# A change to a kernel

A Trainium2 kernel in raw Bass. Each change is traced through the code before it is run; then its result is given, and at the end why.

## The inputs

From the reference program:

~~~python
D_MODEL = 1024
BATCH = 1
SEQ = 2048
DEPTH = 1
DEC_BATCH = 8
DEC_SEQ = 4
PAST_LEN = 4096
PAGE_SIZE = 128
HEAD_DIM = 64
D_MIX = D_MODEL
D_CONV = (3 * D_MIX) // 8
N_MEM_HEADS = 4
D_MEMQ = N_MEM_HEADS * HEAD_DIM
D_SWA = D_MIX - D_CONV - D_MEMQ
N_SWA_HEADS = D_SWA // HEAD_DIM
N_SWA_KV = 2
SWA_GROUP = N_SWA_HEADS // N_SWA_KV
D_SWA_KV = N_SWA_KV * HEAD_DIM
N_MEM = 256
CONV_WIDTH = 3
WINDOW = 128
BLOCK = 128
RMS_EPS = 1e-6
NEG_INF = -1e30
SPLIT_SIZES = (D_CONV, D_CONV, D_CONV, D_CONV, D_SWA, D_SWA_KV, D_SWA_KV, D_SWA, D_MEMQ, D_MEMQ)
D_IN = sum(SPLIT_SIZES)
kernel_name = "hymba_conv_swa_sink_alibi_memxattn_step"
_drawn_inputs = setup_inputs
def setup_inputs(seed: int = 0) -> dict:
    key = jax.random.key(seed)
    ks = jax.random.split(key, 20)
    f32 = jnp.float32
    swa_buf = min(WINDOW, PAST_LEN)
    nrm = lambda k, shape, s=1.0: jax.random.normal(k, shape, f32) * s
    return {
        "x_prompt": nrm(ks[0], (BATCH, SEQ, D_MODEL)),
        "x_sample": nrm(ks[1], (DEC_BATCH, DEC_SEQ, D_MODEL)),
        "mem_prompt": nrm(ks[2], (BATCH, N_MEM, D_MODEL)),
        "state_conv": nrm(ks[3], (DEPTH, DEC_BATCH, CONV_WIDTH - 1, D_CONV)),
        "cache_swa_k": nrm(ks[4], (DEPTH, DEC_BATCH, swa_buf, N_SWA_KV, HEAD_DIM)),
        "cache_swa_v": nrm(ks[5], (DEPTH, DEC_BATCH, swa_buf, N_SWA_KV, HEAD_DIM)),
        "cache_mem_k": nrm(ks[6], (DEPTH, DEC_BATCH, N_MEM, N_MEM_HEADS, HEAD_DIM)),
        "cache_mem_v": nrm(ks[7], (DEPTH, DEC_BATCH, N_MEM, N_MEM_HEADS, HEAD_DIM)),
        "pre_norm_g": 1.0 + nrm(ks[8], (DEPTH, D_MODEL), 0.05),
        "post_norm_g": 1.0 + nrm(ks[9], (DEPTH, D_MODEL), 0.05),
        "w_in": nrm(ks[10], (DEPTH, D_MODEL, D_IN), D_MODEL ** -0.5),
        "conv_w": nrm(ks[11], (DEPTH, CONV_WIDTH, D_CONV), CONV_WIDTH ** -0.5),
        "attn_sinks": nrm(ks[12], (DEPTH, N_SWA_HEADS), 0.5),
        "mem_norm_g": 1.0 + nrm(ks[13], (DEPTH, D_MODEL), 0.05),
        "w_mem_k": nrm(ks[14], (DEPTH, D_MODEL, D_MEMQ), D_MODEL ** -0.5),
        "w_mem_v": nrm(ks[15], (DEPTH, D_MODEL, D_MEMQ), D_MODEL ** -0.5),
        "w_out": nrm(ks[16], (DEPTH, D_MIX, D_MODEL), D_MIX ** -0.5),
    }
def setup_inputs(seed=0):
    import zlib
    import numpy as np
    out = dict(_drawn_inputs(seed))
    spreads = {}
    factors = {'attn_sinks': 8.0}
    for name, (base, spread) in spreads.items():
        noise = np.random.default_rng([zlib.crc32(name.encode()), seed]).standard_normal(out[name].shape)
        drawn = base * np.exp(spread * noise) if base else spread * noise
        out[name] = __import__('jax').numpy.asarray(drawn.astype(out[name].dtype))
    for name, factor in factors.items():
        out[name] = (out[name] * factor).astype(out[name].dtype)
    return out
~~~

## The kernel

This version passes the check below. Parts that the changes do not touch are left out, as marked.

~~~python
from contextlib import ExitStack
import concourse.bass as bass
import numpy as np
from concourse import mybir
F32 = mybir.dt.float32
F32R = mybir.dt.float32r
ALU = mybir.AluOpType
ACT = mybir.ActivationFunctionType
AX = mybir.AxisListType
P = 128
D = 1024
KT = D // P
HD = 64
NQ = 4
TP = 512
NBLK = TP // P
NSEQ, ST = 8, 4
NS = NSEQ * ST
GS = 4
TG = GS * ST
NH, NKV, G = 6, 2, 3
MH = 4
NM = 256
# ... lines 24 to 59 left out
def chunks(q):
    return [(0, 256, 0), (256, 256, NS)] if q == 0 else [(0, TP, 0)]
# ... lines 62 to 64 left out
SAMPLE_OUT = 2
def out_blocks(q):
    return NBLK + (q == SAMPLE_OUT)
# ... lines 68 to 97 left out
UNIT, PJ, BEFORE, FREE_ACT, FREE_DVE = {}, {}, {}, {}, {}
def _count():
# ... lines 100 to 105 left out
    for q in range(NQ):
        for name, s in unit_order(q):
# ... lines 108 to 126 left out
            elif name[0] == "O" and name[2] == str(KPS[-1]):
                d += 1
                FREE_DVE[q, name[:2], s] = d
        j += 3
_count()
def last_unit(key):
    return UNIT[(*key, len(subs(*key)) - 1)]
# ... lines 134 to 139 left out
for _q in range(NQ):
    for _j in range(3):
        for _c in range(len(chunks(_q))):
            CONV[_q, _j, _c] = len(CONV) + 1
# ... lines 144 to 155 stand in the diff
STAT = {("a", 0): 0, ("a", 1): 1, ("b", 0): 2, ("b", 1): 3, ("b", 2): 4, ("m", 0): 5, ("m", 1): 6}
for _q in range(1, NQ):
    for _b in range(NBLK):
# ... lines 159 to 164 left out
H_AT = {(q, c, k): (0 if q == 0 else 16 + 8 * (q - 1)) + 8 * c + k + 1
        for q in range(NQ) for c in range(len(chunks(q))) for k in range(KT)}
STAT_TILES = [8, 11, 14, 17]
HALF_OF = [slice(0, HD), slice(HD, P)]
LAST_ROWS = [(b, slice(0, D)) for b in range(NBLK - 1)] + [(NBLK - 1, slice(h * FH, (h + 1) * FH)) for h in range(2)]
def layer(nc, x_prompt, x_sample, mem_rows, xt_d, xts_d, mt_d, weights, state_d, kt_d, cache_v, mkt_d, cache_mv, ck_old,
          cv_old, gains, post_g, post_gs, cw_d, sinks, sink_s_d, xs_q, quarters_d, ident_d, bias_d, seen_d, bias_s_d, y_prompt, y_sample, conv_p, k_p,
          v_p, mk_p, mv_p, conv_s, k_old, k_new, v_old, v_new):
    with ExitStack() as ctx:
        def sb(name, shape, dt=F32):
            return ctx.enter_context(nc.sbuf_tensor(name, shape, dt))
        def at_(name, shape, offset, dt=F32):
            return nc.alloc_sbuf_tensor_at(name, shape, dt, offset=offset)
        def sem(name):
            return ctx.enter_context(nc.semaphore(name))
        def sems(names):
            return [sem(n) for n in names.split()]
        TH = TP + NS
# ... lines 183 to 195 left out
        v_raw = early("v_raw", [P, TH])
# ... lines 197 to 210 left out
        v_sb = sb("v_sb", [P, 1 + NBLK, NKV, HD])
        mk_sb = sb("mk_sb", [P, 2, NM])
        mv_sb = sb("mv_sb", [P, 2, NM])
# ... lines 214 to 222 left out
        o_nat = at_("o_nat", [P, NBLK, D], att_at)
        o_nat_s = at_("o_nat_s", [P, 2 * P], att_at + NBLK * D * 4)
        xs_res = at_("xs_res", [P, 2 * P], att_at + (NBLK + 1) * D * 4)
        assert (NBLK + 2) * D * 4 <= nc.sbuf_base - att_at, nc.sbuf_base - att_at
        first_rows = at_("first_rows", [P, 7, D], att_at)
        assert 7 * D * 4 <= nc.sbuf_base - att_at, nc.sbuf_base - att_at
        x_sq = at_("x_sq", [P, KT, 2 * P], att_at)
        gate_at = nc.sbuf_base
        gate = sb("gate", [P, 5, TP])
        cc_t, c_t, g_t = sb("cc_t", [P, TH]), sb("c_t", [P, TH]), sb("g_t", [P, TH])
        x_t0 = at_("x_t0", [P, KT * 2 * P], gate_at)
        assert KT * 2 * P * 4 <= nc.sbuf_base - gate_at
        res = at_("res", [P, NBLK, D], gate_at)
# ... lines 236 to 244 stand in the diff
        u_s = sb("u_s", [P, 3, NSEQ, 2 + ST])
        tail_s, u_tail = sb("tail_s", [P, 3, NSEQ, 2]), sb("u_tail", [P, 3, 2])
        st_in = sb("st_in", [P, 3, NSEQ, 2])
        cwt = sb("cwt", [P, 3, 3])
        gain = sb("gain", [P, 2, KT])
# ... lines 250 to 254 left out
        ident, ones = sb("ident", [P, P]), sb("ones", [P, P])
# ... lines 256 to 258 left out
        o_sum, mo_sum = sb("o_sum", [P, G, P]), sb("mo_sum", [P, 2 * P])
        kn_t = sb("kn_t", [P, NS])
        vn_t = [sb(f"vn_t{g}", [TG, P]) for g in range(2)]
        q_bd = sb("q_bd", [P, NSEQ, 32])
        mq_bd = sb("mq_bd", [P, NSEQ, 2, 32])
        bias_s = sb("bias_s", [P, P + TG])
# ... lines 265 to 268 left out
        osel, mosel = sb("osel", [P, G, TG]), sb("mosel", [P, 2, TG])
        pj = [ctx.enter_context(nc.psum_tensor(f"pj{i}", [P, 512], F32)) for i in range(3)]
        pa = [ctx.enter_context(nc.psum_tensor(f"pa{i}", [P, 512], F32)) for i in range(5)]
# ... lines 272 to 278 stand in the diff
        cache_loaded = sem("cache_loaded")
        zeroed, w_split = sems("zeroed w_split")
        squares, means, rstds, diags, spread = sems("squares means rstds diags spread")
        x_scaled, h_his, h_ready, m_scaled, m_his, m_ready = sems("x_scaled h_his h_ready m_scaled m_his m_ready")
        proj_done, free_act, free_dve, act_half = sems("proj_done free_act free_dve act_half")
        mv_ready, nat_turned, nat_out, carried = sems("mv_ready nat_turned nat_out carried")
        sw_s, sw_max, sw_exp, sw_p, sw_turned, sw_pt, sw_pv = sems("sw_s sw_max sw_exp sw_p sw_turned sw_pt sw_pv")
        sw_y32, sw_yhi, sw_y = sems("sw_y32 sw_yhi sw_y")
        mm_s, mm_max, mm_exp, mm_p, mm_turned, mm_pt, mm_pv = sems("mm_s mm_max mm_exp mm_p mm_turned mm_pt mm_pv")
        mm_y32, mm_yhi, mm_y = sems("mm_y32 mm_yhi mm_y")
        cv_y32, cv_yhi, cv_y = sems("cv_y32 cv_yhi cv_y")
        ss_done, ss_max, ss_exp, sp_ready, sp_turned, spt_ready, so_done, so_copied, so_turned, so_sel, sy_ready = sems(
            "ss_done ss_max ss_exp sp_ready sp_turned spt_ready so_done so_copied so_turned so_sel sy_ready")
        o_squares, o_means, o_rstds, y_rows = sems("o_squares o_means o_rstds y_rows")
        s_sums, s_mean, s_rstd = sems("s_sums s_mean s_rstd")
        y_stored, last_stored = sems("y_stored last_stored")
        tails, v_stored = sems("tails v_stored")
        dve_step, pool_step = sems("dve_step pool_step")
        def chain(eng, semaphore):
            n = [0]
            def step(ins):
                n[0] += 1
                ins.then_inc(semaphore, 1)
                return n[0]
            def need(token):
                eng.wait_ge(semaphore, token)
            return step, need
        def wait_bank(eng, key):
# ... lines 307 to 309 left out
            elif before is not None:
                eng.wait_ge(free_dve, FREE_DVE[before])
        def wait_used(eng, key):
            if key in FREE_ACT:
                eng.wait_ge(free_act, FREE_ACT[key])
            else:
                eng.wait_ge(free_dve, FREE_DVE[key])
        def wait_gate(eng, key):
            if key[0] == 0:
                eng.wait_ge(gated, HALF[key])
            else:
                eng.wait_ge(free_dve, FREE_DVE[key])
# ... lines 322 to 342 left out
        def _(sp):
# ... lines 344 to 365 left out
            sp.dma_start(x_t[:, at:at + KT * apart].rearrange("p (k t) -> p k t", k=KT)[:, :, 2 * P:2 * P + NS],
                         xts_d).then_inc(xts_loaded, 16)
# ... lines 368 to 381 left out
            for q in range(NQ):
                base, n_in = POS[q, "V0"], len(in_tiles(q))
                for t in range(4, n_in + 8 + 4):
# ... lines 385 to 405 left out
                    if q == NQ - 1 and t == 6:
                        sp.wait_ge(free_act, FREE_ACT[q, "V0", 0])
                        sp.dma_start(v_p, v_raw[:, TP - P:TP]).then_inc(v_stored, 16)
                        sp.wait_ge(free_act, FREE_ACT[q, "K0", 0])
                        sp.dma_start(k_p, k_sb[:, TP:TP + P]).then_inc(last_stored, 16)
# ... lines 411 to 415 left out
                    if q == 0 and t == 14:
# ... lines 417 to 419 left out
                        sp.dma_start(mv_p, mv_sb[:]).then_inc(last_stored, 16)
                        wait_used(sp, (0, "K0", 1))
                        sp.dma_start(v_new, v_raw[:, TP:TH]).then_inc(v_stored, 16)
# ... lines 423 to 429 left out
                    if t == n_in + 3:
                        if q + 1 < NQ:
                            sp.wait_ge(proj_done, last_unit((q, "CB2")))
# ... lines 433 to 448 left out
            for n, (b, cols) in enumerate(LAST_ROWS):
                sp.wait_ge(y_rows, rows_made(NQ - 2) + n + 1)
                a = (NQ - 1) * TP + b * P
                sp.dma_start(y_prompt[0, a:a + P, cols], o_nat[:, b, cols]).then_inc(y_stored, 16)
            sp.wait_ge(y_stored, rows_stored(NQ - 2) + len(LAST_ROWS) * 16)
# ... lines 454 to 457 left out
        def _(pool):
            step, need = chain(pool, pool_step)
# ... lines 460 to 490 left out
            for n in range(3, len(SEQ)):
# ... lines 492 to 500 left out
                if q == SAMPLE_OUT + 1 and name == ROLES[1]:
                    pool.wait_ge(s_mean, 1)
# ... lines 503 to 505 left out
            for b in range(NBLK):
                pool.wait_ge(o_means, NQ + b)
# ... lines 508 to 510 left out
        def _(pe):
            def mm(out, lhsT, rhs, start, stop):
                return pe.matmul(out, lhsT, rhs, start=start, stop=stop)
            def spread_rstd(bank, a, n, ns, count):
                pe.wait_ge(diags, count)
                last = mm(pa[bank][:, 0:n], ones[:], diag[:, a:a + n], True, True)
                if ns:
                    last = mm(pa[bank][:, n:n + ns], ones[0:NS, :], diag[0:NS, TP:TH], True, True)
                last.then_inc(spread, 1)
            def terms(out, wh, wl, ah, al, first, last):
                mm(out, wh, ah, first, False)
                mm(out, wh, al, False, False)
                return mm(out, wl, ah, False, last)
            def sample_sums():
                pe.wait_ge(o_squares, 2 * NBLK * (SAMPLE_OUT + 1) + 2)
# ... lines 526 to 544 stand in the diff
                g = q - 1
                pe.wait_ge(cache_loaded, q * 5 * 16)
                pe.wait_ge(ss_max, 2 * g + 1)
                pe.wait_ge(free_dve, FREE_DVE[q - 1, "O0", out_blocks(q - 1) - 1])
                pe.wait_ge(h_ready, H_AT[q, 0, KT - 1])
                for s in range(GS):
                    mm(pa[3][32 * s:32 * s + 32, 0:P + TG], q_bd[:, g * GS + s, :], kt_s[:, s, :], True, True)
                for s in range(GS):
                    for p in range(2):
                        last = mm(pa[4][32 * s:32 * s + 32, 0:NM], mq_bd[:, g * GS + s, p, :], mkt_s[:, s, p, :],
                                  p == 0, p == 1)
                last.then_inc(ss_done, 1)
            def sample_turn(q):
                pe.wait_ge(sp_ready, q)
                pe.transpose(pa[3][:, 0:P], prob_s[:, 0:P], ident[:])
                pe.transpose(pa[3][0:TG, P:2 * P], prob_s[:, P:P + TG], ident[:])
                for kt in range(2):
                    last = pe.transpose(pa[3][:, (2 + kt) * P:(3 + kt) * P], mprob_s[:, kt * P:(kt + 1) * P], ident[:])
                last.then_inc(sp_turned, 1)
            def sample_values(q):
                pe.wait_ge(spt_ready, q)
                for s in range(GS):
                    r = slice(32 * s, 32 * s + 32)
                    mm(pa[4][r, 0:P], pt_s[:, r], v_c[:, s, :], True, False)
                for s in range(GS):
                    r = slice(32 * s, 32 * s + 32)
                    mm(pa[4][r, 0:P], ptn_s[:, r], vn_t[q - 1][:], False, True)
                for kt in range(2):
                    for s in range(GS):
                        r = slice(32 * s, 32 * s + 32)
                        last = mm(pa[4][r, P:3 * P], mpt_s[:, kt, r], memv_c[:, kt, s, :], kt == 0, kt == 1)
                last.then_inc(so_done, 1)
            def sample_rows_turn(q):
                pe.wait_ge(so_copied, q)
                for n in range(3):
                    last = pe.transpose(pa[3][:, n * P:(n + 1) * P], o_s[:, n * P:(n + 1) * P], ident[:])
                last.then_inc(so_turned, 1)
# ... lines 582 to 588 stand in the diff
                    pe.wait_ge(sw_y32, NBLK * q + i)
                for pair in range(0, NH, 2):
                    for e in range(2):
                        for h in SCORES[pair:pair + 2]:
                            r, place = HALF_OF[h // G], PLACE.index(h)
                            if h == 2 and e == 0:
                                pe.wait_ge(sw_s, NH * (NBLK * q + i) + 1)
                            a, own = (place % 2) * 2 * W + e * HD, i * P + e * HD
                            last = mm(pa[place // 2][HALF_OF[e], a:a + W + HD], q_sb[r, h % G, own:own + HD],
                                      k_sb[r, own:own + W + HD], True, True)
                            if e:
                                last.then_inc(sw_s, 1)
            def swa_turn(q, i):
                for a in range(3):
                    pe.wait_ge(sw_p, 3 * (NBLK * q + i) + a + 1)
                    for e in range(2):
                        last = pe.transpose(pa[a][:, e * P:(e + 1) * P], prob[:, 2 * a + e, 0:P], ident[:])
# ... lines 606 to 611 stand in the diff
                                  pt[:, kv, kt, :, :].rearrange("p a b -> p (a b)"), kt == 0, kt == 1)
                last.then_inc(sw_pv, 1)
            def mem_scores(q, i):
                gr, p = i // 2, i % 2
                wait_used(pe, (q, f"M{p}", len(chunks(q)) - 1))
                if i == 0 and q == 0:
                    pe.wait_ge(mv_ready, 2)
                elif i == 0:
                    pe.wait_ge(free_dve, FREE_DVE[q - 1, "O0", out_blocks(q - 1) - 1])
                    pe.wait_ge(h_ready, H_AT[q, 0, KT - 1])
                    pe.wait_ge(so_sel, min(q, 2))
                else:
                    pe.wait_ge(mm_y32, NBLK * q + i)
                for tb in range(2):
                    for e in range(2):
                        for hh in range(2):
                            at_q = gr * 2 * P + tb * P + e * HD
                            last = mm(pa[3 + hh][HALF_OF[e], tb * NM:(tb + 1) * NM], mq_sb[HALF_OF[hh], p, at_q:at_q + HD],
                                      mk_sb[HALF_OF[hh], p, :], True, True)
                last.then_inc(mm_s, 1)
            def mem_turn(q, i):
                for hh in range(2):
                    pe.wait_ge(mm_p, 2 * (NBLK * q + i) + hh + 1)
                    for kt in range(2):
                        for tb in range(2):
                            last = pe.transpose(pa[3 + hh][:, (2 * kt + tb) * P:(2 * kt + tb + 1) * P],
                                                mprob[:, 2 * hh + tb, kt * P:(kt + 1) * P], ident[:])
                    last.then_inc(mm_turned, 1)
            def mem_values(q, i):
                pe.wait_ge(mm_pt, 2 * (NBLK * q + i + 1))
                p = i % 2
# ... lines 643 to 649 stand in the diff
                n = POS[q, name]
                slot = n % WS
                wh, wl = (t[slot][:].rearrange("p (k f) -> p k f", k=KT) for t in (w_hi, w_lo))
                out = proj_bank(q, name, c)[:, 0:chunks(q)[c][1] + chunks(q)[c][2]]
# ... lines 654 to 666 left out
                last = terms(out, wh[:, k, :], wl[:, k, :], piece(h_hi, q, c, k), piece(h_lo, q, c, k), k == 0,
                             k == KT - 1)
                if k == KT - 1:
                    last.then_inc(proj_done, 1)
            def project(q, name, c, part):
                quarters = 4 // len(chunks(q))
                for k in range(part * KT // quarters, (part + 1) * KT // quarters):
                    project_k(q, name, c, k)
            def project_first(c):
                for at_k in range(KT + max(FIRST_LAGS[c])):
                    if c == 1 and at_k == 5:
                        spread_rstd(3, 0, 256, 0, 1)
                    if c == 0 and 0 < at_k < FIRST_LAGS[0][1]:
                        warm(1)
                    for name, lag in zip(FIRST, FIRST_LAGS[c]):
                        if 0 <= at_k - lag < KT:
                            project_k(0, name, c, at_k - lag)
            def warm(n):
# ... lines 685 to 695 stand in the diff
                slot = n % WS
                if part == 0:
                    wait_split(pe, n)
                if name[:2] == "MK":
                    wh, wl = (t[slot][:].rearrange("p (k f) -> p k f", k=KT) for t in (w_hi, w_lo))
                    if part == 0:
                        wait_bank(pe, (0, name, 0))
                    for k in (2 * part, 2 * part + 1):
                        if name == "MK0":
                            pe.wait_ge(m_ready, k + 1)
                        last = terms(pj[PJ[0, name, 0]][:, 0:NM], wh[:, k, :], wl[:, k, :], m_hi[:, k, :],
                                     m_lo[:, k, :], k == 0, k == KT - 1)
                    if part == 3:
                        last.then_inc(proj_done, 1)
                else:
                    wh, wl = (t[slot][:].rearrange("p (k f) -> p k f", k=4) for t in (w_hi, w_lo))
# ... lines 712 to 718 stand in the diff
                        out = pa[3 + b][:, 0:NM]
                        mm(out, m_hi[:, k, rows], wh[:, kk, :], k == 0, False)
                        mm(out, m_hi[:, k, rows], wl[:, kk, :], False, False)
                        last = mm(out, m_lo[:, k, rows], wh[:, kk, :], False, k == KT - 1)
                    if part == 3 or (half == 1 and part == 1):
                        last.then_inc(proj_done, 1)
            def out_bank(q, half, b):
                if half == 0:
                    return pa[b] if b < NBLK else pj[PJ[q, "O0", b]]
                return pj[PJ[q, "O1", b]] if b < 3 else pa[b - 3]
            def out_tile(q, half, kp, b):
                n = POS[q, f"O{half}{kp}"]
# ... lines 731 to 733 left out
                if b == 0:
                    wait_split(pe, n)
                    if half == 0:
# ... lines 737 to 742 left out
                        if first and q == SAMPLE_OUT:
                            pe.wait_ge(sy_ready, 2)
                if first and half == 0:
# ... lines 746 to 752 stand in the diff
                    if b < 3:
                        wait_bank(pe, (q, "O1", b))
                    else:
                        pe.wait_ge(free_dve, FREE_DVE[q, "O0", b - 3])
                out = out_bank(q, half, b)
                for kk in range(2):
                    k = 2 * kp + kk
                    if b == NBLK:
                        raw = w_raw[n % RAW][:].rearrange("p (k f) -> p k f", k=2)
                        for g in range(4):
                            last = mm(out[g * NS:(g + 1) * NS, 0:P], y_s[:, k, :], raw[:, kk, g * P:(g + 1) * P],
                                      first and kk == 0, kp == KPS[-1] and kk == 1)
                        continue
                    yh, yl = y_hi[:, k, b * P:(b + 1) * P], y_lo[:, k, b * P:(b + 1) * P]
                    mm(out[:], yh, wh[:, kk, :], first and kk == 0, False)
                    mm(out[:], yh, wl[:, kk, :], False, False)
# ... lines 769 to 775 stand in the diff
            project_first(0)
            first_sums()
            project_first(1)
            spread_rstd(4, 256, 256, NS, 2)
            pe.wait_ge(ident_loaded, 16)
            for q in range(NQ):
                for t, name in enumerate(in_tiles(q)):
                    for part in range(4):
                        s = 4 * t + part
                        if name in MEM_TILES:
                            project_mem(name, part)
                        elif q or name not in FIRST:
                            per = 4 // len(chunks(q))
                            project(q, name, part // per, part % per)
                        if q == 0 and s == M_AT:
                            wait_used(pe, (0, "K0", 1))
# ... lines 792 to 799 stand in the diff
                            if s == SM_T:
                                sample_turn(q)
                            if s == SM_V:
                                sample_values(q)
                            if s == SM_O:
                                sample_rows_turn(q)
                        for i in range(NBLK):
# ... lines 807 to 815 stand in the diff
                                mem_scores(q, i)
                for half in range(2):
                    if half and q == NQ - 1:
                        for kp in KPS[:2]:
                            for b in range(NBLK):
                                out_tile(q, half, kp, b)
                        for b in range(NBLK):
                            for kp in KPS[2:]:
                                out_tile(q, half, kp, b)
                        continue
# ... lines 826 to 834 stand in the diff
                return act.activation(out, in_, ACT.Copy, scale=scale)
            def first_square(b, rows=P):
                act.wait_ge(first_loaded[b], 16)
# ... lines 838 to 843 left out
            def h_hi_of(q, c, k):
# ... lines 845 to 848 left out
                if (q, c, k) == (0, 1, 0):
                    act.wait_ge(xts_loaded, 16)
                copy(piece(h_hi, q, c, k), x_piece(q, c, k), gain[:, 0, k:k + 1]).then_inc(h_his, 1)
            def m_hi_of(k):
                act.wait_ge(m_scaled, k + 1)
                copy(m_hi[:, k, :], m_t[:, k, :], gain[:, 1, k:k + 1]).then_inc(m_his, 1)
            def evac(q, name, c):
# ... lines 856 to 867 left out
                if name[:2] == "MK":
                    copy(mk_sb[:, int(name[2]), :], ps[:, 0:NM]).then_inc(free_act, 1)
                elif name == "K0":
                    act.wait_ge(carried, q)
                    copy(k_sb[:, W + a:W + a + n], ps[:, 0:n]).then_inc(free_act, 1)
                elif name[0] in "QM":
                    j = int(name[1])
                    copy((q_sb if name[0] == "Q" else mq_sb)[:, j, a:a + n], ps[:, 0:n], SCALE).then_inc(free_act, 1)
                elif name == "V0":
                    act.wait_ge(nat_turned, q)
                    copy(v_raw[:, a:a + n], ps[:, 0:n]).then_inc(free_act, 1)
                elif name[0] == "Z" or name[:2] == "CZ":
                    i = HALF[q, name, c]
                    z = [key for key in HALF if HALF[key] < i and (key[1][0] == "Z" or key[1][:2] == "CZ")]
# ... lines 882 to 885 left out
                elif name[:2] == "CC":
                    j = int(name[2])
                    if j:
                        act.wait_ge(free_dve, FREE_DVE[q, f"CH{j - 1}", len(chunks(q)) - 1])
                    else:
                        act.wait_ge(y_rows, rows_made(q - 1))
                    copy(cc_t[:, a:a + n], ps[:, 0:n]).then_inc(free_act, 1)
            def memory_values():
                for kt in range(2):
                    act.wait_ge(proj_done, UNIT[0, "MV1", kt])
                    copy(mv_sb[:, kt, :], pa[3 + kt][:, 0:NM]).then_inc(mv_ready, 1)
            def values(q):
                act.wait_ge(nat_turned, q + 1)
                if q:
# ... lines 900 to 907 stand in the diff
                act.activation(ssexp[:], sink_s[:], ACT.Exp, bias=snmx[:])
                act.activation(mprob_s[:], pa[4][:, 0:NM], ACT.Exp, bias=tnmx[:], accum_out=tsum[:]).then_inc(ss_exp, 1)
            def swa_exp(q, i):
                for a in range(3):
                    act.wait_ge(sw_max, 3 * (NBLK * q + i) + a + 1)
# ... lines 913 to 916 left out
            def mem_exp(q, i):
                for hh in range(2):
                    act.wait_ge(mm_max, 2 * (NBLK * q + i) + hh + 1)
                    for u in (2 * hh, 2 * hh + 1):
                        last = act.activation(mprob[:, u, :], pa[3 + hh][:, (u % 2) * NM:(u % 2 + 1) * NM], ACT.Exp,
                                              bias=nmmx[:, u:u + 1], accum_out=msums[:, u:u + 1])
                    last.then_inc(mm_exp, 1)
            def mem_pt(q, i):
                for hh in range(2):
                    act.wait_ge(mm_turned, 2 * (NBLK * q + i) + hh + 1)
                    copy(mpt[:, hh, :, :, :].rearrange("p k t b -> p (k t b)"), pa[3 + hh][:]).then_inc(mm_pt, 1)
# ... lines 928 to 936 left out
            def swa_y_hi(q, i):
# ... lines 938 to 942 left out
                copy(y_hi[:, 3:6, i * P:(i + 1) * P], o_sum[:]).then_inc(sw_yhi, 1)
            def mem_y_hi(q, i):
                act.wait_ge(mm_y32, NBLK * q + i + 1)
                gr, p = i // 2, i % 2
                copy(y_hi[:, 6 + p, gr * 2 * P:(gr + 1) * 2 * P], mo_sum[:]).then_inc(mm_yhi, 1)
# ... lines 948 to 954 left out
            def out_square(q, half, b):
                bank = ((pa[b] if b < NBLK else pj[PJ[q, "O0", b]]) if half == 0 else
                        pj[PJ[q, "O1", b]] if b < 3 else pa[b - 3])
                act.wait_ge(proj_done, UNIT[q, f"O{half}{KPS[-1]}", b])
# ... lines 959 to 961 left out
                act.activation(junk, bank[:, 0:n], ACT.Square,
                               accum_out=o_parts[:, b, half:half + 1]).then_inc(o_squares, 1)
# ... lines 964 to 971 left out
            def keep(c):
                cols = slice(0, 2 * P) if c == 0 else slice(2 * P, TH)
                act.wait_ge(spread, 1 + c)
                copy(sp_r[:, cols], pa[3 + c][:, 0:cols.stop - cols.start])
                act.activation(sp_r2[:, cols], pa[3 + c][:, 0:cols.stop - cols.start], ACT.Square).then_inc(kept, 1)
# ... lines 977 to 980 left out
            act.dma_start(ident[:], ident_d).then_inc(ident_loaded, 16)
            act.wait_ge(ones_set, 1)
# ... lines 983 to 987 left out
            copy(w_hi[1][:], w_raw[1][:]).then_inc(first_his, 1)
            for i in range(4):
                act.activation(x_sq[:, 2 * i:2 * i + 2, :].rearrange("p k t -> p (k t)"),
                               x_t0[:, 4 * i * P:4 * (i + 1) * P], ACT.Square).then_inc(x_squares, 1)
# ... lines 992 to 1004 left out
            for q in range(NQ):
                for t, name in enumerate(in_tiles(q)):
                    for part in range(4):
                        s = 4 * t + part
                        per = 4 // len(chunks(q)) if name not in MEM_TILES else 4
                        if part % per == per - 1 and (q or name not in FIRST):
                            evac(q, name, part // per)
                            if name[:2] == "CB":
                                conv_hi(q, int(name[2]), part // per)
# ... lines 1014 to 1029 stand in the diff
                            row_square(q + 1, STAT_TILES.index(t + 2))
                        for i in range(NBLK):
# ... lines 1032 to 1038 stand in the diff
                                mem_exp(q, i)
                for half in range(2):
                    for o in range(4):
                        if q + 1 < NQ and (half, o) in ((0, 1), (0, 2), (0, 3), (1, 0)):
                            for k in range(2 * (4 * half + o - 1), 2 * (4 * half + o)):
                                h_hi_of(q + 1, 0, k)
                    for b in range(out_blocks(q)):
                        out_square(q, half, b)
        @block.vector
        def _(dve):
            step, need = chain(dve, dve_step)
            def sub(out, whole, high):
                return dve.tensor_tensor(out, whole, high.bitcast(F32), ALU.subtract)
            def means_of(group):
                a, b = SPAN[group]
                dve.wait_ge(squares, b - N_FIRST)
                dve.tensor_scalar(mean[:, a:b], ssq[:, a:b], 1.0 / D, EPS, ALU.mult, ALU.add).then_inc(means, 1)
            def scale_x(q, c, k, bank):
                x = piece(x_t, q, c, k)
                if k == 0:
                    dve.wait_ge(spread, GROUP[q])
                if k % 2 == 0:
                    dve.wait_ge(xt_loaded[4 * c + k // 2], 16 * (q + 1))
                dve.tensor_tensor(x, x, pa[bank][:, 0:chunks(q)[c][1] + chunks(q)[c][2]], ALU.mult).then_inc(x_scaled, 1)
# ... lines 1063 to 1067 left out
            def first_lo():
                dve.wait_ge(first_his, 1)
                for a in range(0, D, 2 * P):
                    part = slice(a, a + 2 * P)
                    sub(w_lo[1][:, part], w_raw[1][:, part], w_hi[1][:, part]).then_inc(k_split, 1)
            def raw_evac(name, c):
# ... lines 1074 to 1077 left out
                dve.wait_ge(kept, 1 + c)
# ... lines 1079 to 1104 left out
                last.then_inc(free_dve, 1)
            def raw_gate(name, c):
# ... lines 1107 to 1111 left out
                dve.wait_ge(free_dve, FREE_DVE[0, name, c])
# ... lines 1113 to 1123 left out
            def scale_m(k):
                if k == 0:
                    dve.wait_ge(spread, GROUP["m"])
# ... lines 1127 to 1134 left out
            def evac(q, name, c):
# ... lines 1136 to 1173 left out
                last.then_inc(free_dve, 1)
            def conv(q, j):
                dve.wait_ge(free_dve, FREE_DVE[q, f"CH{j}", len(chunks(q)) - 1])
# ... lines 1177 to 1194 left out
                if q == NQ - 1 and j == 2:
                    dve.tensor_copy(u_tail[:, j, :], u_buf[:, j % 2, TP:TP + 2]).then_inc(tails, 1)
                else:
                    u_kept[j] = step(dve.tensor_copy(u_tail[:, j, :], u_buf[:, j % 2, TP:TP + 2]))
            def conv_y(q, j, c):
                a, n, ns = chunks(q)[c]
                cols = slice(a, a + n + ns)
                dve.wait_ge(free_dve, FREE_DVE[q, f"CB{j}", c])
# ... lines 1203 to 1258 left out
            def swa_max(q, i):
# ... lines 1260 to 1266 left out
                for a in range(3):
# ... lines 1268 to 1274 left out
                    last.then_inc(sw_max, 1)
# ... lines 1276 to 1283 left out
            def swa_pt(q, i):
                for a, out in enumerate((pt[:, 0, :, 0:2, :], pt[:, 1, :, 0:2, :], pt[:, :, :, 2, :])):
                    dve.wait_ge(sw_turned, 3 * (NBLK * q + i) + a + 1)
                    turned = pa[a][:, 0:2 * P].rearrange("p (e t) -> p e t", e=2)
                    dve.tensor_tensor(out if a < 2 else out.rearrange("p e k t -> p k e t"),
                                      turned.unsqueeze(1).to_broadcast([P, 2, 2, P]),
                                      seen[:].unsqueeze(2).to_broadcast([P, 2, 2, P]), ALU.mult).then_inc(sw_pt, 1)
# ... lines 1291 to 1297 left out
            def mem_norm(q, i):
                for hh in range(2):
                    us = slice(2 * hh, 2 * hh + 2)
                    dve.wait_ge(mm_exp, 2 * (NBLK * q + i) + hh + 1)
                    need(step(dve.reciprocal(mrden[:, us], msums[:, us])))
                    dve.tensor_tensor(mprob[:, us, :], mprob[:, us, :],
                                      mrden[:, us].unsqueeze(2).to_broadcast([P, 2, NM]), ALU.mult).then_inc(mm_p, 1)
            def swa_y32_of(q, i):
                dve.wait_ge(sw_pv, NBLK * q + i + 1)
                wait_gate(dve, (q, "Z2", len(chunks(q)) - 1))
# ... lines 1308 to 1311 left out
                dve.wait_ge(sw_yhi, NBLK * q + i + 1)
                sub(y_lo[:, 3:6, i * P:(i + 1) * P], o_sum[:], y_hi[:, 3:6, i * P:(i + 1) * P]).then_inc(sw_y, 1)
            def mem_y32_of(q, i):
# ... lines 1315 to 1321 stand in the diff
                gr, p = i // 2, i % 2
                cols = slice(gr * 2 * P, (gr + 1) * 2 * P)
                dve.wait_ge(mm_yhi, NBLK * q + i + 1)
                sub(y_lo[:, 6 + p, cols], mo_sum[:], y_hi[:, 6 + p, cols]).then_inc(mm_y, 1)
            def carry(q):
                dve.wait_ge(sw_pv, NBLK * (q + 1))
                dve.tensor_copy(k_sb[:, 0:W], k_sb[:, TP:TP + W])
                dve.tensor_copy(v_sb[:, 0, :, :], v_sb[:, NBLK, :, :]).then_inc(carried, 1)
            squares_before = [0]
            def out_rows(q, half, b):
                bank = ((pa[b] if b < NBLK else pj[PJ[q, "O0", b]]) if half == 0 else
# ... lines 1333 to 1336 left out
                cols = slice(half * n, (half + 1) * n)
                out, g = (o_nat[:, b, cols], g_post[:, cols]) if b < NBLK else (o_nat_s[:, cols], g_post_s[:, cols])
                dve.tensor_tensor(out, bank[:, 0:n], g, ALU.mult).then_inc(free_dve, 1)
            def last_mean(b):
                dve.wait_ge(o_squares, squares_before[0] + 1)
                need(step(dve.tensor_reduce(o_sums[:, b:b + 1], o_parts[:, b, :], AX.X, ALU.add)))
                dve.tensor_scalar(o_mean[:, b:b + 1], o_sums[:, b:b + 1], 1.0 / D, EPS, ALU.mult, ALU.add).then_inc(
                    o_means, 1)
            def last_rows(b):
# ... lines 1346 to 1348 left out
                dve.wait_ge(free_dve, FREE_DVE[q, "O1", b])
                for block, cols in LAST_ROWS:
                    if block == b:
                        o = o_nat[:, b, cols]
                        dve.scalar_tensor_tensor(out=o, in0=o, scalar=o_rstd[:, b:b + 1], in1=res[:, b, cols],
                                                 op0=ALU.mult, op1=ALU.add).then_inc(y_rows, 1)
            def out_means(q):
                need(step(dve.tensor_reduce(o_sums[:], o_parts[:, 0:NBLK, :], AX.X, ALU.add)))
                dve.tensor_scalar(o_mean[:], o_sums[:], 1.0 / D, EPS, ALU.mult, ALU.add).then_inc(o_means, 1)
            def final_rows(q):
                dve.wait_ge(o_rstds, q + 1)
                dve.wait_ge(res_loaded, (q + 1) * NBLK * 16)
                dve.wait_ge(free_dve, FREE_DVE[q, "O1", out_blocks(q) - 1])
                for b in range(NBLK):
                    dve.scalar_tensor_tensor(out=o_nat[:, b, :], in0=o_nat[:, b, :], scalar=o_rstd[:, b:b + 1],
                                             in1=res[:, b, :], op0=ALU.mult, op1=ALU.add).then_inc(y_rows, 1)
                if q == SAMPLE_OUT:
                    dve.wait_ge(s_rstd, 1)
                    dve.wait_ge(xs_loaded, 16)
                    dve.scalar_tensor_tensor(out=o_nat_s[:], in0=o_nat_s[:], scalar=o_rstd_s[:], in1=xs_res[:],
                                             op0=ALU.mult, op1=ALU.add).then_inc(y_rows, 1)
            def sample_mean():
                dve.wait_ge(s_sums, 1)
                need(step(dve.tensor_reduce(o_sum_s[:], pa[2][:, 0:2], AX.X, ALU.add)))
                dve.tensor_scalar(o_mean_s[:], o_sum_s[:], 1.0 / D, EPS, ALU.mult, ALU.add).then_inc(s_mean, 1)
            dve.memset(ones[:], 1.0).then_inc(ones_set, 1)
# ... lines 1375 to 1377 left out
            dve.memset(v_sb[:, 0, :, :], 0.0)
# ... lines 1379 to 1381 left out
            dve.wait_ge(zeroed, 1)
            dve.wait_ge(gain_loaded, 16)
# ... lines 1384 to 1389 stand in the diff
                    dve.wait_ge(x_sums, 1)
                    dve.tensor_scalar(mean[:, 0:2], pa[4][:, 0:2], 1.0 / D, EPS, ALU.mult, ALU.add).then_inc(means, 1)
# ... lines 1392 to 1397 left out
            for q in range(NQ):
                names = in_tiles(q)
                for t, name in enumerate(names):
                    for part in range(4):
                        s = 4 * t + part
                        per = 4 // len(chunks(q)) if name not in MEM_TILES else 4
                        if q == 0 and part == 2 and (name[0] == "Z" or name[:2] == "CZ"):
                            raw_gate(name, 0)
                        if q == 0 and part == 0 and t and (names[t - 1][0] == "Z" or names[t - 1][:2] == "CZ"):
# ... lines 1407 to 1430 left out
                        if q in (1, 2):
# ... lines 1432 to 1439 left out
                            if s == SM_V:
                                sample_rows(q)
# ... lines 1442 to 1448 stand in the diff
                                swa_y32_of(q, i)
                                mem_y32_of(q, i)
# ... lines 1451 to 1457 stand in the diff
                                mem_max(q, i)
                            if s == ATT_S[q, i] + 3:
                                swa_norm(q, i)
                            if s == ATT_S[q, i] + 4:
                                mem_norm(q, i)
                if q + 1 < NQ:
# ... lines 1464 to 1466 left out
                for half in range(2):
                    for o in range(4):
                        if q + 1 < NQ and (half, o) in ((0, 1), (0, 2), (0, 3), (1, 0)):
                            for k in range(2 * (4 * half + o - 1), 2 * (4 * half + o)):
# ... lines 1471 to 1504 left out
    for at_ in (OFF["Q"], 5 * DC + 2 * P):
# ... lines 1506 to 1571 left out
~~~

## The check

Each version is built for the chip and then run in the instruction-level simulator with its race detector on. The run must end, and the outputs must be finite and agree with the reference within bounds. A version can fail by a data race, a semaphore race, a deadlock, NaN or inf, wrong values, a read of memory that it has not written, or a refusal by the build. The simulator fills memory that was never written with NaN and refuses most reads of bytes that still belong to an earlier tile.

## Change 1, to the kernel above

~~~diff
--- before.py
+++ after.py
@@ -144,12 +144,11 @@
 def conv_end(q, j):
     return CONV[q, j, len(chunks(q)) - 1]
 ATT_S = {(q, i): (27, 45, 61, 77)[i] + (16 if q == 0 else 0) for q in range(NQ) for i in range(NBLK)}
-SW_T = {key: s + 8 for key, s in ATT_S.items()}
-MM_T = {key: s + 9 for key, s in ATT_S.items()}
+ATT_T = {key: s + 9 for key, s in ATT_S.items()}
 ATT_V = {key: s + 13 for key, s in ATT_S.items()}
 SM_S, SM_T, SM_V, SM_O = 10, 16, 19, 22
 M_AT = 17
-WARM = 9
+WARM = 5
 ROWS_AT = 5
 PLACE = [0, 1, 3, 4, 2, 5]
 SCORES = [5, 0, 3, 1, 4, 2]
@@ -236,9 +235,8 @@
         assert NBLK * D * 4 <= nc.sbuf_base - gate_at
         gate_s = sb("gate_s", [P, 5, NS])
         x_row = sb("x_row", [P, D])
-        tanh_at = nc.sbuf_base
         tanh_t = sb("tanh_t", [P, 2, TP])
-        diag = at_("diag", [P, TH], tanh_at)
+        diag = sb("diag", [P, TH])
         sp_r, sp_r2 = sb("sp_r", [P, TH]), sb("sp_r2", [P, TH])
         z_t = sb("z_t", [P, 2, TX - 2 * P])
         u_buf = sb("u_buf", [P, 2, 2 + TP])
@@ -272,7 +270,8 @@
         ident_loaded, gain_loaded, const_loaded, post_loaded = sems("ident_loaded gain_loaded const_loaded post_loaded")
         first_loaded = {b: sem(f"first_loaded{b}") for b in range(N_FIRST, 7)}
         row_loaded, res_loaded, xs_loaded, mt_loaded = sems("row_loaded res_loaded xs_loaded mt_loaded")
-        ones_set, x_squares, x_sums, first_his, xts_loaded = sems("ones_set x_squares x_sums first_his xts_loaded")
+        ones_set, x_squares, x_added, x_sums, first_his, xts_loaded = sems(
+            "ones_set x_squares x_added x_sums first_his xts_loaded")
         w0_loaded, w_pieces, k_split, kept, gated = sems("w0_loaded w_pieces k_split kept gated")
         xt_loaded = [sem(f"xt_loaded{i}") for i in range(8)]
         w_loaded = [sem(f"w_loaded{s}") for s in range(RAW)]
@@ -526,19 +525,12 @@
                 pe.wait_ge(free_dve, FREE_DVE[SAMPLE_OUT, "O0", 2])
                 mm(pa[2][:, 0:2], quarters_of[:], o_parts[:, NBLK, :], True, True).then_inc(s_sums, 1)
             def nat_turn(q):
-                if q == SAMPLE_OUT + 1:
-                    pe.wait_ge(s_mean, 1)
                 wait_used(pe, (q, "V0", len(chunks(q)) - 1))
+                for b in range(NBLK):
+                    last = pe.transpose(pa[b // 2][:, (2 + b % 2) * P:(3 + b % 2) * P], v_raw[:, b * P:(b + 1) * P], ident[:])
                 if q == 0:
-                    wait_used(pe, (0, "Q0", 1))
-                if q:
-                    pe.wait_ge(free_dve, FREE_DVE[q - 1, "O0", out_blocks(q - 1) - 1])
-                for b in range(NBLK):
-                    last = pe.transpose(pa[2][:, b * P:(b + 1) * P], v_raw[:, b * P:(b + 1) * P], ident[:])
-                if q == 0:
-                    pe.wait_ge(kept, 1)
                     for g in range(2):
-                        last = pe.transpose(pa[3][0:TG, g * P:(g + 1) * P], v_raw[:, TP + g * TG:TP + (g + 1) * TG],
+                        last = pe.transpose(pa[2][0:TG, (2 + g) * P:(3 + g) * P], v_raw[:, TP + g * TG:TP + (g + 1) * TG],
                                             ident[:])
                 last.then_inc(nat_turned, 1)
             def sample_scores(q):
@@ -582,7 +574,8 @@
             def swa_scores(q, i):
                 if i == 0:
                     wait_used(pe, (q, "Q2", len(chunks(q)) - 1))
-                    pe.wait_ge(nat_out, q + 1)
+                    if q == SAMPLE_OUT + 1:
+                        pe.wait_ge(s_mean, 1)
                     if q:
                         pe.wait_ge(free_dve, FREE_DVE[q - 1, "O1", out_blocks(q - 1) - 1])
                 else:
@@ -606,6 +599,8 @@
                     last.then_inc(sw_turned, 1)
             def swa_values(q, i):
                 pe.wait_ge(sw_pt, 3 * (NBLK * q + i + 1))
+                if i == 0:
+                    pe.wait_ge(nat_out, q + 1)
                 for kt in range(2):
                     for kv in range(NKV):
                         last = mm(pa[1][HALF_OF[kv], 0:G * P], v_sb[:, i + kt, kv, :],
@@ -643,7 +638,7 @@
                 for kt in range(2):
                     for hh in range(2):
                         a = (2 * p + hh) * HD
-                        last = mm(pa[4][HALF_OF[hh], 0:2 * P], mv_sb[:, kt, a:a + HD],
+                        last = mm(pa[3][HALF_OF[hh], 0:2 * P], mv_sb[:, kt, a:a + HD],
                                   mpt[:, hh, kt, :, :].rearrange("p a b -> p (a b)"), kt == 0, kt == 1)
                 last.then_inc(mm_pv, 1)
             def project_k(q, name, c, k):
@@ -685,11 +680,9 @@
                 for _ in range(n):
                     mm(pa[2][:, 0:P], ones[:], ones[:], True, True)
             def first_sums():
+                pe.wait_ge(x_added, 1)
                 for b in range(2):
-                    for k in range(KT):
-                        if b == 0 and k % 2 == 0:
-                            pe.wait_ge(x_squares, k // 2 + 1)
-                        last = mm(pa[4][:, b:b + 1], x_sq[:, k, b * P:(b + 1) * P], ones[:, 0:1], k == 0, k == KT - 1)
+                    last = mm(pa[4][:, b:b + 1], x_sq[:, 0, b * P:(b + 1) * P], ones[:, 0:1], True, True)
                 last.then_inc(x_sums, 1)
             def project_mem(name, part):
                 n = POS[0, name]
@@ -712,7 +705,6 @@
                     half, b = int(name[2]), part // 2
                     if half == 0 and part == 0:
                         pe.wait_ge(kept, 2)
-                        pe.wait_ge(nat_out, 1)
                     rows = slice(b * P, (b + 1) * P)
                     for kk in (2 * (part % 2), 2 * (part % 2) + 1):
                         k = 4 * half + kk
@@ -746,7 +738,7 @@
                     if b < 3:
                         pe.wait_ge(sw_y32, NBLK * (q + 1))
                     elif b == 3:
-                        pe.wait_ge(mm_pt, 2 * NBLK * (q + 1))
+                        pe.wait_ge(mm_y32, NBLK * (q + 1))
                     else:
                         wait_bank(pe, (q, "O0", b))
                 elif first:
@@ -769,7 +761,7 @@
                     last = mm(out[:], yl, wh[:, kk, :], False, kp == KPS[-1] and kk == 1)
                 last.then_inc(proj_done, 1)
             pe.wait_ge(ones_set, 1)
-            for a in range(2):
+            for a in range(3):
                 for c in range(4):
                     mm(pa[a][:, c * P:(c + 1) * P], ones[:], ones[:], True, True)
             warm(WARM)
@@ -792,8 +784,6 @@
                             spread_rstd(1, 0, NM, 0, 3)
                         if s == 0 and q == SAMPLE_OUT + 1:
                             sample_sums()
-                        if s == 9 and q or s == 21 and q == 0:
-                            nat_turn(q)
                         if q in (1, 2):
                             if s == SM_S:
                                 sample_scores(q)
@@ -807,9 +797,12 @@
                             if s == ATT_V[q, i]:
                                 swa_values(q, i)
                                 mem_values(q, i)
-                            if s == SW_T[q, i]:
+                                if i == NBLK - 1 and q + 1 < NQ:
+                                    spread_rstd(4, 0, TP, 0, 3 + q + 1)
+                            if s == ATT_T[q, i]:
                                 swa_turn(q, i)
-                            if s == MM_T[q, i]:
+                                if i == 0:
+                                    nat_turn(q)
                                 mem_turn(q, i)
                             if s == ATT_S[q, i]:
                                 swa_scores(q, i)
@@ -826,9 +819,6 @@
                     for o, kp in enumerate(KPS):
                         for b in range(out_blocks(q)):
                             out_tile(q, half, kp, b)
-                        if half == 0 and o == 0 and q + 1 < NQ:
-                            pe.wait_ge(mm_y32, NBLK * (q + 1))
-                            spread_rstd(4, 0, TP, 0, 3 + q + 1)
         @block.scalar
         def _(act):
             def copy(out, in_, scale=1.0):
@@ -900,8 +890,10 @@
                     act.wait_ge(carried, q)
                 if q == 0:
                     for g in range(2):
-                        copy(vn_t[g][:], pa[3][0:TG, g * P:(g + 1) * P])
-                copy(v_sb[:, 1:1 + NBLK, :, :].rearrange("p b v d -> p (b v d)"), pa[2][:]).then_inc(nat_out, 1)
+                        copy(vn_t[g][:], pa[2][0:TG, (2 + g) * P:(3 + g) * P])
+                for a in range(2):
+                    last = copy(v_sb[:, 1 + 2 * a:3 + 2 * a, :, :].rearrange("p b v d -> p (b v d)"), pa[a][:, 2 * P:4 * P])
+                last.then_inc(nat_out, 1)
             def sample_exp(q):
                 act.wait_ge(ss_max, 2 * q)
                 act.activation(prob_s[:], prob_s[:], ACT.Exp, bias=snmx[:], accum_out=ssum[:])
@@ -1014,16 +1006,14 @@
                         if q == 0 and s == M_AT - 4:
                             act.wait_ge(spread, 2)
                             diag_of("m", 0, 2)
-                        if q + 1 < NQ and name == "CB2" and part == 1:
-                            wait_gate(act, (q, "CZ2", len(chunks(q)) - 1))
+                        if q + 1 < NQ and name == "CB1" and part == 1:
+                            act.wait_ge(spread, 3 + q)
                             diag_of(q + 1, 0, NBLK)
                         if q == 0 and M_AT < s <= M_AT + 4:
                             for k in range(2 * (s - M_AT - 1), 2 * (s - M_AT)):
                                 m_hi_of(k)
                         if q == 0 and name == "MV1" and part == 3:
                             memory_values()
-                        if s == 9 and q or s == 21 and q == 0:
-                            values(q)
                         if q in (1, 2) and s == SM_S:
                             sample_exp(q)
                         if q + 1 < NQ and part == 3 and t + 2 in STAT_TILES:
@@ -1032,7 +1022,9 @@
                             if s == ATT_V[q, i]:
                                 swa_y_hi(q, i)
                                 mem_y_hi(q, i)
-                            if s == MM_T[q, i]:
+                            if s == ATT_T[q, i]:
+                                if i == 0:
+                                    values(q)
                                 mem_pt(q, i)
                             if s == ATT_S[q, i]:
                                 swa_exp(q, i)
@@ -1315,7 +1307,7 @@
                 gr, p = i // 2, i % 2
                 dve.wait_ge(mm_pv, NBLK * q + i + 1)
                 wait_gate(dve, (q, f"Z{3 + p}", len(chunks(q)) - 1))
-                dve.scalar_tensor_tensor(out=mo_sum[:], in0=pa[4][:, 0:2 * P], scalar=0.5,
+                dve.scalar_tensor_tensor(out=mo_sum[:], in0=pa[3][:, 0:2 * P], scalar=0.5,
                                          in1=gate[:, 3 + p, gr * 2 * P:(gr + 1) * 2 * P], op0=ALU.mult,
                                          op1=ALU.mult).then_inc(mm_y32, 1)
             def mem_y_lo(q, i):
@@ -1384,6 +1376,10 @@
             for k in range(KT):
                 h_lo_of(0, 0, k)
             first_lo()
+            for i in range(1, 4):
+                dve.wait_ge(x_squares, i + 1)
+                need(step(dve.tensor_tensor(x_sq[:, 0:2, :], x_sq[:, 0:2, :], x_sq[:, 2 * i:2 * i + 2, :], ALU.add)))
+            dve.tensor_tensor(x_sq[:, 0, :], x_sq[:, 0, :], x_sq[:, 1, :], ALU.add).then_inc(x_added, 1)
             for k in range(KT):
                 h_lo_of(0, 1, k)
                 if k == 2:
@@ -1442,7 +1438,7 @@
                             if s == SM_O + 1:
                                 sample_select(q)
                                 sample_y(q)
-                        if q + 1 < NQ and name == "CH2" and part == 3:
+                        if q + 1 < NQ and name == "CH1" and part == 3:
                             means_of(q + 1)
                         for i in range(NBLK):
                             if s == ATT_V[q, i]:
@@ -1451,7 +1447,7 @@
                             if s == ATT_V[q, i] + 1:
                                 swa_y_lo(q, i)
                                 mem_y_lo(q, i)
-                            if s == SW_T[q, i]:
+                            if s == ATT_T[q, i]:
                                 swa_pt(q, i)
                             if s == ATT_S[q, i]:
                                 swa_max(q, i)
~~~

### Trace

1. Hunks in order.
- `SW_T`/`MM_T` merge into `ATT_T` = `ATT_S`+9; `WARM` 9→5.
- `diag` gets its own SBUF instead of aliasing `tanh_t`.
- New semaphore `x_added`.
- `nat_turn`: V transposes go to `pa[0]`/`pa[1]` columns 256:512, sample V to `pa[2][0:16, 256:512]`; waits on `s_mean`, Q0, `free_dve` O0, `kept` removed.
- `swa_scores`: `nat_out` wait replaced by `s_mean` (q=3).
- `swa_values`: gains `nat_out` wait at i=0.
- `mem_values` writes `pa[3]` instead of `pa[4]`.
- `first_sums`: one matmul per block on `x_sq[:, 0]` after `x_added`.
- `project_mem`: `nat_out` wait dropped.
- `out_tile` b=3: `mm_pt` → `mm_y32`.
- Warm-up covers `pa[0..2]`.
- PE loop: `nat_turn` moves between `swa_turn(q,0)` and `mem_turn`; `spread_rstd(4,…)` moves after `mem_values(q,3)`.
- ACT `values` reads the new places; `diag_of(q+1)` at CB1 after `spread >= 3+q`; `values` called at `ATT_T[q,0]`.
- DVE `mem_y32_of` reads `pa[3]`; four adds on `x_sq`; `means_of` at CH1; `swa_pt` at `ATT_T`.

2. Do the banks used by `nat_turn` conflict at `ATT_T[q,0]` (s=52 for q=0, s=36 otherwise)? PE runs `swa_turn(q,0)`: for a=0,1,2 it writes `pa[a][:, 0:256]` on all 128 partitions and does `last.then_inc(sw_turned, 1)` once per a, giving 1, 2, 3 for q=0. DVE `swa_pt` waits `sw_turned >= 1`, reads `pa[0][:, 0:2*P]`, then `pa[1]` at 2, `pa[2]` at 3. Next on PE comes `nat_turn(0)`, whose only wait is `wait_used(pe, (q,"V0",…))`, a counter met long before s=52. It writes `pa[0][:, 256:384]`, `pa[0][:, 384:512]`, `pa[1][:, 256:512]`, then `pa[2][0:16, 256:512]`. No `sw_pt` wait stands between; PE first waits `sw_pt` in `swa_values`, four steps later. So the PE write to bank `pa[0]` and DVE's read of bank `pa[0]` have no order, though the columns are disjoint. Each `pa[i]` is `[P, 512]` F32, 2 KiB per partition, one bank. The Trainium skill, "PSUM — Partial Sum Buffer", states that two engines on one bank and quadrant collide even at disjoint columns, and that PSUM must be guarded by bank. This is a bank conflict, with no ordering on any schedule, for every q.

3. Does ACT `values(q)` add another? It waits `nat_turned >= q+1` and `carried >= q`, then reads `pa[2][0:16, 256:512]` (q=0), `pa[0][:, 256:512]`, `pa[1][:, 256:512]`. `nat_turned` orders it after PE, not after DVE's `swa_pt` reads of columns 0:256 of those banks. ACT's previous waits in the printed code (`sw_max`, `mm_max`) concern earlier DVE instructions. The same skill page counts ScalarE read against VectorE read on one bank as a collision. A second unordered pair, just after the first.

4. Later reuse of these banks. `swa_values(q,0)` writes `pa[1][:, 0:384]`, overlapping 256:384; it waits `nat_out >= q+1`, raised on the last ACT copy, the `pa[1]` read, and that closes the overwrite and the `v_sb[:, 1:5]` read. Whether that increment also covers the earlier copies rests on the ScalarE queue being strict FIFO. `swa_scores(q,1)` follows `sw_y32`, which follows `sw_pv`, so `pa[0]` and `pa[2]` are rewritten only after `nat_out`. Shapes: `v_sb[:, 1:3]` is 2·2·64 = 256 columns, equal to `2*P:4*P`.

5. `vn_t` timing. Written by ACT at q=0, s=52; first read in `sample_values(1)` on PE, behind PE's `nat_out >= 1` wait at s=56 of q=0. Ordered. `v_raw` is overwritten by `evac` V0 after `act.wait_ge(nat_turned, q)`, and `nat_turn(q-1)` lies in the previous quarter, so no cycle forms.

6. The removed waits. `s_mean` protected `pa[2][:, 0:2]`; the first later writer of `pa[2]` in q=3 is now `swa_scores(3,0)`, which takes the wait. The O0 wait is covered by the O1 wait in `swa_scores`, since O1 evacuations come later on DVE's counter. `kept` and `nat_out` in `project_mem` guarded `pa[3]`, which `nat_turn` no longer writes. The Q0 wait at q=0 is followed by a Q2 wait in `swa_scores`; their relative counters are in lines left out.

7. `mem_values` into `pa[3]`. It waits `mm_pt >= 2*(4q+i+1)`, so ACT has read both `pa[3]` and `pa[4]`. DVE reads `pa[3][:, 0:256]` after `mm_pv`. Next writers: `mem_scores(q,i+1)` after `mm_y32 >= 4q+i+1`; for i=3, `out_tile` b=3 writes `pa[3]` after `mm_y32 >= 4(q+1)`, the value the last read produces. Each head half is its own pair of quadrants with `start` at kt=0. This holds.

8. `spread_rstd(4, 0, 512, 0, 4+q)` at `ATT_V[q,3]` (s=106 for q=0, s=90 otherwise). `pa[4]` was last read by `mem_pt(q,3)`, awaited by `mem_values` just before it on PE. It needs `diags >= 4+q`, raised by `diag_of(q+1)` at CB1. `spread` values: 1, 2, 3 early in q=0, then 4+q; ACT's wait for 3+q names the previous reader of `diag`, so the overwrite is safe. Whether CB1 falls before s=90 depends on `in_tiles`, which is left out, as is the position of CH1 against `STAT_TILES`.

9. The `x_sq` adds. ACT writes pair j and raises `x_squares` to j+1. The add for i=1 waits 2, i=2 waits 3, i=3 waits 4, each covering pair 0 and pair i. `need(step(...))` fences each read-after-write, including the last before the final add, which raises `x_added` to 1. Operands are F32 SBUF from partition 0. PE then sums over partitions into `pa[4][:, 0:1]` and `[:, 1:2]`; the second `start` clears bits only, and column 0 keeps its data. Cycle? These adds follow `h_lo_of(0,0,k)` and `first_lo`, which `project_first(0)` needs, and come before `h_lo_of(0,1,k)`, which `project_first(1)` needs after `first_sums`. In the printed lines the squares stand behind ACT's wait for `ones_set` only. No cycle shows. `x_sq` aliases `first_rows` at `att_at`; the loads into it are left out.

10. Space: `diag` adds 544·4 = 2176 bytes per partition, placed after `res` and its assert. The total cannot be formed. One semaphore is added. The warm-up writes all of `pa[2]`, a pure PE write.

11. Weighing. The firm fault is step 2: PE's V transposes into `pa[0]`, `pa[1]`, `pa[2]` run with no order against DVE's `swa_pt` reads of the same banks, first at q=0, s=52, followed by ACT's unordered reads in step 3. The bytes are disjoint, so the outcome depends on the detector judging by bank, which the check lists as a race. An SBUF overflow from `diag` would come earlier but is only possible. The forecast is a PSUM bank conflict.

Verdict before the run: it fails with a data race (chance of passing: 14 in 100).

### Result

The version failed with a data race.

~~~text
PsumBankConflict: PSUM bank conflict (core 0): DVE READ(pa0) and the earlier PE WRITE(pa0) both use PSUM bank 3, partitions 0-31, and nothing orders them: the earlier instruction is PE instruction #596 and engine DVE is only synchronized with PE instructions through #590.
Prior Instruction I-2395 :  PE Matmult out=[dt.float32@pa0_set+384:[[512, 128], [1, 128]]] in=[dt.float32@ident_set:[[128, 128], [1, 128]], dt.float32@v_raw_50_set+128:[[544, 128], [1, 128]]] start_tensor_calc=True stop_tensor_calc=True is_transpose=True tile_size=(128, 128) tile_position=(0, 0) 
Current Instruction I-8002 : DVE TensorTensor wait:S[sw_turned]>=1 out=[dt.float32@pt_set:[[1536, 128], [384, 2], [1, 256]]] in=[dt.float32@pa0_set:[[512, 128], [0, 2], [1, 256]], dt.float32@seen_set:[[256, 128], [128, 2], [0, 2], [1, 128]]] op=AluOpType.mult  update:S[sw_pt]++1
~~~

## Trying a fix

Step 2 found this pair: PE I-2395, the transpose of block 1 into `pa0` columns 384:512, against DVE I-8002, the `swa_pt` read behind `sw_turned` 1. PE must wait for `sw_pt` 3·(4q+1) in `nat_turn`, which orders step 3's ACT reads also.

~~~diff
--- before.py
+++ after.py
@@ -526,4 +526,5 @@
                 mm(pa[2][:, 0:2], quarters_of[:], o_parts[:, NBLK, :], True, True).then_inc(s_sums, 1)
             def nat_turn(q):
+                pe.wait_ge(sw_pt, 3 * (NBLK * q + 1))
                 wait_used(pe, (q, "V0", len(chunks(q)) - 1))
                 for b in range(NBLK):
~~~

All three `swa_pt` reads of block 0 now end before PE writes any V transpose, and `nat_turned` carries that order to ACT's `values`. DVE needs only `sw_turned`, already raised by `swa_turn`, so no cycle shows. The remaining risk is a second fault hidden by the first, chiefly where the earlier `spread_rstd` waits for `diags`: the positions of CH1, CB1 and the Pool step for `rstds` are left out. A pass is more likely than not. Chance of passing: 77 in 100.

The patched version passed the check.

The run confirms that the wait clears the reported conflict and that no second fault stops the check; it was a simulator run, and the patched version was not run on a chip. The patch cures the fault. It orders more than the rule asks: the first V transpose into `pa[0]` now also waits for the reads of `pa[1]` and `pa[2]`, and `mem_turn`, which follows in PE's order, is held with it. By the printed code, a wait before the first transpose into each bank, for counts 1 and 2 past `3 * NBLK * q`, with 3 before the sample rows at q = 0, would order every pair too; that version was not run.

## Why change 1 failed

The Trainium skill, "PSUM — Partial Sum Buffer", gives the rule: two engines on one bank and quadrant need an order even at disjoint columns, read against read included. On a chip, an overlap in time raises a collision error and can return wrong data. Before the change `nat_turn` ran at step 9 or 21, ahead of the attention, and `swa_scores` waited for `nat_out`.

The trace in hindsight. Step 2 decided it, and its spacing of four steps is right: `ATT_V` minus `ATT_T` is 13 - 9. The pair of step 3, ACT's reads against `swa_pt`, was not reported in the failing run; in the patched version it is ordered, because `nat_turned` is raised after PE's wait for `sw_pt`. Step 11 says that the check lists a conflict by bank as a race; the list names a data race and no bank, and it is the message that shows the detector judging by bank. Steps 6, 8, 9 and 10 rested partly on left-out lines. The failing version was built, which settles the space doubt over `diag`. The patched version keeps the `spread_rstd`, CB1, CH1 and `x_sq` edits and passes, which settles those doubts for the simulator only.

To carry over. When a change packs a second result into spare columns of a PSUM bank, or moves PE work next to a semaphore increment, check every pair of accesses by different engines to the same bank and 32-partition quadrant, reads against reads included: a wait on the later engine, direct or through other engines, must cover the end of the earlier access.
